# A change to a kernel

A Trainium2 kernel in raw Bass. Each change is traced through the code before it is run; then its result is given, and at the end why.

## The inputs

From the reference program:

~~~python
D_MODEL = 1024
BATCH = 1
SEQ = 1024
DEPTH = 1
PLE_DIM = 256
EPS = 1e-6
N_HEADS = 8
QK_NOPE = 64
QK_ROPE = 32
QK_HEAD = QK_NOPE + QK_ROPE
V_HEAD = 64
Q_LORA = 256
KV_LORA = 128
ROPE_THETA = 10000.0
Q_BLOCK = 128
ATTN_WIDTH = N_HEADS * V_HEAD
POOL_WINDOWS = (2, 4, 8, 16)
POOL_GROUPS = 4
POOL_WIDTH = 512
POOL_GROUP_DIM = POOL_WIDTH // POOL_GROUPS
N_EXPERTS = 32
TOP_K = 4
D_EXPERT = 1024
SWIGLU_ALPHA = 1.702
SWIGLU_LIMIT = 7.0
EXPERT_BLOCK = 128
IN_SPLITS = (Q_LORA, Q_LORA + KV_LORA, Q_LORA + KV_LORA + QK_ROPE,
             Q_LORA + KV_LORA + QK_ROPE + POOL_WIDTH)
IN_PROJ_WIDTH = Q_LORA + KV_LORA + QK_ROPE + POOL_WIDTH + 2 * D_MODEL
kernel_name = "hybrid_mla_pool_moe_ple_block"
~~~

The reference program's inputs, by name, type and shape:

~~~text
x: float32 [1, 1024, 1024]
p: float32 [1, 1, 1024, 256]
positions: int32 [1, 1024]
g_mix: float32 [1, 1024]
w_in: float32 [1, 1024, 2976]
g_q_lat: float32 [1, 256]
w_q_b: float32 [1, 256, 768]
g_kv_lat: float32 [1, 128]
w_kv_b: float32 [1, 128, 1024]
g_q_head: float32 [1, 96]
g_k_nope: float32 [1, 64]
g_k_rope: float32 [1, 32]
w_pool: float32 [1, 4, 128, 128]
pool_scale: float32 [1, 512]
w_attn_out: float32 [1, 512, 1024]
w_pool_out: float32 [1, 512, 1024]
w_o: float32 [1, 1024, 1024]
g_ffn: float32 [1, 1024]
w_router: float32 [1, 1024, 32]
b_router: float32 [1, 32]
w_gate_up: float32 [1, 32, 1024, 2048]
b_gate_up: float32 [1, 32, 2048]
w_down: float32 [1, 32, 1024, 1024]
b_down: float32 [1, 32, 1024]
g_ple: float32 [1, 1024]
w_ple_gate: float32 [1, 1024, 1024]
w_ple: float32 [1, 256, 1024]
~~~

## The kernel

This version passes the check below. Parts that the changes do not touch are left out, as marked.

~~~python
from contextlib import ExitStack
import numpy as np
import concourse.bass as bass
from concourse import mybir
ALU = mybir.AluOpType
ACT = mybir.ActivationFunctionType
AX = mybir.AxisListType
F32 = mybir.dt.float32
BF16 = mybir.dt.bfloat16
I32 = mybir.dt.int32
U32 = mybir.dt.uint32
P = 128
# ... lines 13 to 16 left out
TOP_K = 4
POOL_WINDOWS = (2, 4, 8, 16)
NEG = -1e30
BANK = 512
WIDTHS = (160, 156, 152, 148, 144, 140, 136, 132, 128)
WIDTH = WIDTHS[0]
# ... lines 23 to 37 left out
def nothing(n, b):
    pass
def pair_loop(eng, tiles, body, first=0):
# ... lines 41 to 43 left out
def view(arena, start, *dims):
    flat = arena[:, start:start + int(np.prod(dims))]
    if len(dims) == 1:
        return flat
    names = "abc"[:len(dims)]
    return flat.rearrange(
        f"p ({' '.join(names)}) -> p {' '.join(names)}", **{n: d for n, d in zip(names, dims)})
def build(nc, x, p, positions, g_mix, w_in, g_q_lat, w_q_b, g_kv_lat, w_kv_b, g_q_head, g_k_nope,
          g_k_rope, w_pool, pool_scale, w_attn_out, w_pool_out, w_o, g_ffn, w_router, b_router,
          w_gate_up, b_gate_up, w_down, b_down, g_ple, w_ple_gate, w_ple, out):
    S, D = x.shape[1:]
    T = S // P
    K = D // P
# ... lines 57 to 67 left out
    E = w_router.shape[2]
    FF = w_down.shape[2]
    KF = FF // P
# ... lines 71 to 76 left out
    ROWS = S * TOP_K
# ... lines 78 to 84 left out
    y_dram = nc.dram_tensor("expert_rows", [S * TOP_K + WIDTH, D], F32).ap()
    item_dram = nc.dram_tensor("items", [ITEM_ROWS, ITEM_FIELDS], I32).ap()
    with ExitStack() as top:
        def sb(name, shape, dt=F32, ctx=top):
            return ctx.enter_context(nc.sbuf_tensor(name, shape, dt))
# ... lines 90 to 92 left out
        arena_a = sb("arena_a", [P, 8192])
# ... lines 94 to 105 left out
        def wait_value(eng, sem, value):
            if not isinstance(value, int):
                value = eng.to_reg(value)
                eng.wait_ge(always, 1)
            eng.wait_ge(sem, value)
# ... lines 111 to 129 left out
            def sem(n):
                if n not in sems:
                    sems[n] = ctx.enter_context(nc.semaphore(f"{name}_{n}"))
                return sems[n]
# ... lines 134 to 136 left out
        def front():
            ctx, sem = stage("front")
            PAD = POOL_WINDOWS[-1]
            with ctx:
# ... lines 141 to 190 left out
                with nc.Block() as block:
                    @block.sync
                    def _(sp):
                        sp.dma_start(xt[0], x2d[0:P, :]).then_inc(sem("x0"), 16)
                        sp.dma_start(gain_row[:, :], g_mix[0].partition_broadcast(P)).then_inc(sem("gain"), 16)
# ... lines 196 to 213 left out
                    def _(pool):
# ... lines 215 to 227 left out
                        pool.dma_start(g_qh, g_q_head[0].partition_broadcast(P)).then_inc(sem("g_small"), 16)
                        pool.dma_start(g_kn, g_k_nope[0].partition_broadcast(P)).then_inc(sem("g_small"), 16)
                        pool.dma_start(g_kr, g_k_rope[0].partition_broadcast(P)).then_inc(sem("g_small"), 16)
# ... lines 231 to 241 left out
                        pool.sem_inc(sem("rotated"), 2)
# ... lines 243 to 493 left out
                    def _(dve):
# ... lines 495 to 500 left out
                        def angles():
# ... lines 502 to 519 left out
                            for part in (c1, c2, c3):
                                dve.wait_ge(sem("v"), v)
                                dve.scalar_tensor_tensor(ang, turns, -part, ang, ALU.mult, ALU.add).then_inc(sem("v"), 1)
                                dve.scalar_tensor_tensor(ang_c, turns_c, -part, ang_c, ALU.mult, ALU.add).then_inc(sem("v"), 1)
# ... lines 524 to 575 left out
                        def windows(n):
# ... lines 577 to 583 left out
                            for j in range(G):
                                into, lo = sums[j % 2], 2 * shift - 1
# ... lines 586 to 591 left out
                            for g, window in enumerate(POOL_WINDOWS):
                                first = PAD + (window if n == 0 else 0)
# ... lines 594 to 626 left out
        def attend():
            ctx, sem = stage("att")
            with ctx:
# ... lines 630 to 646 left out
                with nc.Block() as block:
# ... lines 648 to 652 left out
                    def _(pool):
# ... lines 654 to 665 left out
                        pool.sem_inc(sem("fetched"), 1)
# ... lines 667 to 682 left out
                    def _(pe):
# ... lines 684 to 691 left out
                        def scores(h, b, s):
# ... lines 693 to 696 left out
                            width = (s + 1) * P
# ... lines 698 to 754 left out
                    def _(act):
                        def keep_q(h, b):
                            for j, (src, dst, half) in enumerate(fills(h, b)):
                                wait_value(act, sem("qk_psum"), 4 * h + (j + 1))
                                act.activation(dst[0:HD, half * BANK:(half + 1) * BANK], turn[half][0:HD, :], ACT.Copy).then_inc(sem("qk_kept"), 1)
# ... lines 760 to 844 left out
        def merge():
            ctx, sem = stage("merge")
            with ctx:
# ... lines 848 to 854 left out
                with nc.Block() as block:
                    @block.sync
                    def _(sp):
# ... lines 858 to 861 left out
                        def load(c, b):
                            s = sem(f"w{b}")
                            sp.dma_start(wga[b], w_in[:, columns(GATE_A, c)].rearrange("(k p) n -> p k n", p=P)).then_inc(s, 16)
                            sp.dma_start(wgp[b], w_in[:, columns(GATE_P, c)].rearrange("(k p) n -> p k n", p=P)).then_inc(s, 16)
                            sp.dma_start(wya[b], w_attn_out[:, columns(0, c)].rearrange("(k p) n -> p k n", p=P)).then_inc(s, 16)
                            sp.dma_start(wyp[b], w_pool_out[:, columns(0, c)].rearrange("(k p) n -> p k n", p=P)).then_inc(s, 16)
# ... lines 868 to 877 left out
                    def _(pe):
# ... lines 879 to 891 left out
                        for n in (0, 1):
                            for j, (src, kk) in enumerate(((attnT, KA), (mixedT, KO))):
                                for k in range(kk):
                                    m = pe.matmul(banks[4 * n + 2 + j][:, :], wy_first[j][:, k, :], src[:, k, n * BANK:(n + 1) * BANK],
                                                  start=(k == 0), stop=(k == kk - 1))
                            m.then_inc(sem("psum_full"), 1)
                        with pe.Fori(0, K // 2 - 1) as i:
# ... lines 899 to 902 left out
                    def _(act):
# ... lines 904 to 909 left out
                        with act.Fori(0, K // 2 - 1) as i:
# ... lines 911 to 914 left out
                    def _(dve):
# ... lines 916 to 927 left out
                        with dve.Fori(0, K // 2 - 1) as i:
# ... lines 929 to 932 left out
                    def _(pool):
                        def column(c, b):
                            for n in (0, 1):
                                wait_value(pool, sem("psum_read"), 2 * c + (n + 1))
                                pool.tensor_tensor(mT[:, bass.ds(c, 1), n * BANK:(n + 1) * BANK].rearrange("p o s -> p (o s)"),
                                                   prod[n][0], prod[n][1], ALU.add).then_inc(sem("merged"), 1)
                        pair_loop(pool, K, column)
        CW = 4 * P
        CT = CW // P
# ... lines 942 to 944 left out
        wd = view(arena_w, 2 * K * FF, KF, D)
        w_gu_here = [top.enter_context(nc.semaphore(f"w_gu{c}")) for c in range(CH)]
        w_dn_here = top.enter_context(nc.semaphore("w_dn"))
        def load_gate_up(eng, e, c):
            for w, at in ((wg, c * CW), (wu, FF + c * CW)):
                eng.dma_start(w[c], w_gate_up[bass.ds(e, 1)][:, :, at:at + CW].rearrange("o (k p) n -> p (o k) n", p=P)).then_inc(w_gu_here[c], 16)
        def load_down(eng, e):
            eng.dma_start(wd, w_down[bass.ds(e, 1)].rearrange("o (k p) n -> p (o k) n", p=P)).then_inc(w_dn_here, 16)
        REST = WIDTH - P
        xg = view(arena_a, 0, D)
        QUARTERS = P // REST
        QW = D // QUARTERS
        xq = view(arena_a, D, QW)
        idx_a = view(arena_m, 11 * WIDTH + 32, 1).bitcast(I32)
        idx_b = view(arena_m, 11 * WIDTH + 33, 1).bitcast(I32)
        idx_q = view(arena_m, 11 * WIDTH + 34, 1).bitcast(I32)
        rows_listed, rows_here, rows_split = (top.enter_context(nc.semaphore(n)) for n in ("rows_listed", "rows_here", "rows_split"))
        h2_quarters = h2_dram.rearrange("s (q w) -> (s q) w", w=QW)
        def gather_rows(pool, slot, i):
            pool.dma_start(idx_a, list_dram[bass.ds(slot, P), :]).then_inc(rows_listed, 16)
            for q in range(QUARTERS):
                pool.dma_start(idx_b[q * REST:(q + 1) * REST, :], list_dram[bass.ds(slot + P, REST), :]).then_inc(rows_listed, 16)
            wait_value(pool, rows_listed, 80 * i)
            pool.tensor_scalar(idx_q, idx_b, float(QUARTERS), quarter[:, :], ALU.mult, ALU.add).then_inc(rows_split, 1)
            pool.indirect_dma_start(xg, None, h2_dram, bass.IndirectOffsetOnAxis(idx_a, 0)).then_inc(rows_here, 16)
            wait_value(pool, rows_split, i)
            pool.indirect_dma_start(xq, None, h2_quarters, bass.IndirectOffsetOnAxis(idx_q, 0)).then_inc(rows_here, 16)
        tok = view(arena_h, 5120, T).bitcast(I32)
        part = view(arena_h, 5130, 1)
        base = view(arena_h, 5536, E)
        start_e = view(arena_h, 6048, E)
        dst = [view(arena_h, 5576 + 4 * b, TOP_K).bitcast(I32) for b in (0, 1)]
        tokb = [view(arena_h, 5584 + b, 1).bitcast(I32) for b in (0, 1)]
        top_all = view(arena_h, 5632, T, 8)
        slot_all, e_all, row_all = (view(arena_a, 7168 + T * TOP_K * j, T, TOP_K) for j in range(3))
        scattered, idx_here = (top.enter_context(nc.semaphore(n)) for n in ("scattered", "idx_here"))
        def route():
            ctx, sem = stage("route")
            with ctx:
                w_out = view(arena_w, 2 * K * FF, K, D)
                xt = [view(arena_a, D * b, D) for b in (0, 1)]
                x1 = [view(arena_a, D * (2 + b), D) for b in (0, 1)]
                h2 = [view(arena_a, D * (4 + b), D) for b in (0, 1)]
                junk = view(arena_a, D * 6, D)
# ... lines 989 to 997 left out
                idxf = view(arena_h, 5200, TOP_K)
                onehot = view(arena_h, 5248, TOP_K, E)
                taken = view(arena_h, 5376, TOP_K, E)
                slot_e = view(arena_h, 5504, E)
                destf = view(arena_h, 5568, TOP_K)
# ... lines 1003 to 1008 left out
                with nc.Block() as block:
                    @block.sync
                    def _(sp):
                        sp.dma_start(gain_row[:, :], g_ffn[0].partition_broadcast(P)).then_inc(sem("gain"), 16)
# ... lines 1013 to 1015 left out
                        sp.dma_start(b_r, b_router[0].partition_broadcast(P)).then_inc(sem("w_r"), 16)
# ... lines 1017 to 1019 left out
                        sp.sem_inc(sem("rows_free"), 2)
                        for n in range(T):
# ... lines 1022 to 1026 left out
                            sp.dma_start(x1_dram[n * P:(n + 1) * P, :], x1[b]).then_inc(sem("stored"), 16)
                            sp.dma_start(h2_dram[n * P:(n + 1) * P, :], h2[b]).then_inc(sem("stored"), 16)
                            sp.wait_ge(sem("stored"), 32 * n + 32)
                            sp.sem_inc(sem("rows_free"), 1)
# ... lines 1031 to 1033 left out
                    def _(pool):
                        pool.memset(zeros, 0).then_inc(sem("zeros"), 1)
                        pool.iota(tok, pattern=[[P, T]], base=0, channel_multiplier=1).then_inc(sem("consts"), 1)
                        pool.iota(part, pattern=[[1, 1]], base=0, channel_multiplier=1,
# ... lines 1038 to 1051 left out
                        def fetch(n, b):
                            if not isinstance(n, int):
                                wait_value(pool, sem("x1_psum"), n - 1)
                            pool.tensor_copy(mts[b], mT[:, :, bass.ds(n * P, P)]).then_inc(sem("fetched"), 1)
                        def scatter(n, b, last=False):
                            pool.tensor_copy(tokb[b], tok[:, bass.ds(n, 1)]).then_inc(sem("tokb"), 1)
                            wait_value(pool, sem("dst"), n + 1)
                            wait_value(pool, sem("tokb"), n + 1)
                            for j in range(TOP_K):
                                pool.indirect_dma_start(list_dram, bass.IndirectOffsetOnAxis(dst[b][:, j:j + 1], 0), tokb[b], None
                                                        ).then_inc(scattered, 16)
                            if not last:
                                wait_value(pool, scattered, 64 * n + 64)
                                pool.sem_inc(sem("dst_free"), 1)
                        pool.sem_inc(sem("dst_free"), 2)
# ... lines 1067 to 1069 left out
                        with pool.Fori(0, T // 2 - 1) as i:
# ... lines 1071 to 1074 left out
                        pool.wait_ge(sem("stored"), 32 * T)
                        pool.wait_ge(idx_here, 2)
                        pool.indirect_dma_start(xg, None, h2_dram, bass.IndirectOffsetOnAxis(idx_a, 0)).then_inc(rows_here, 16)
                        pool.indirect_dma_start(xq, None, h2_quarters, bass.IndirectOffsetOnAxis(idx_q, 0)).then_inc(rows_here, 16)
                    @block.tensor
                    def _(pe):
                        def project(n, b, between):
# ... lines 1082 to 1086 left out
                            for part in range(4):
                                j = part // 2
                                for k in range(part % 2 * K // 2, (part % 2 + 1) * K // 2):
                                    m = pe.matmul(banks[2 * b + j][:, :], tile[:, k, :], w_out[:, k, j * BANK:(j + 1) * BANK],
                                                  start=(k == 0), stop=(k == K - 1))
                                if part == 3:
                                    m.then_inc(sem("x1_psum"), 1)
                                if between and part:
                                    between[part - 1](n - 1, 1 - b)
# ... lines 1096 to 1112 left out
                        with pe.Fori(0, T // 2 - 1) as i:
# ... lines 1114 to 1127 left out
                    def _(act):
# ... lines 1129 to 1137 left out
                        with act.Fori(0, T // 2 - 1) as i:
# ... lines 1139 to 1145 left out
                    def _(dve):
# ... lines 1147 to 1154 left out
                        then(dve.tensor_scalar(start_e, iota_e[:, :], float(S), None, ALU.mult))
# ... lines 1156 to 1158 left out
                        def norm(n, b):
# ... lines 1160 to 1162 left out
                            for j in (0, 1):
                                half = slice(j * BANK, (j + 1) * BANK)
# ... lines 1165 to 1178 left out
                        def choose(n, b, last=False):
# ... lines 1180 to 1189 left out
                            dve.tensor_copy(top_all[:, bass.ds(n, 1), :].rearrange("p o e -> p (o e)"), top8)
                            step(3, dve.tensor_copy(idxf, idx8[:, 0:TOP_K]))
                            step(4, dve.tensor_tensor(onehot, iota_e[:, :].unsqueeze(1).broadcast_to([P, TOP_K, E]),
                                                      idxf.unsqueeze(2).broadcast_to([P, TOP_K, E]), ALU.is_equal))
# ... lines 1194 to 1199 left out
                            step(6, dve.tensor_tensor(taken, onehot, slot_e.unsqueeze(1).broadcast_to([P, TOP_K, E]), ALU.mult))
# ... lines 1201 to 1206 left out
                            dve.tensor_copy(slot_all[:, bass.ds(n, 1), :].rearrange("p o k -> p (o k)"), destf)
                            dve.tensor_copy(e_all[:, bass.ds(n, 1), :].rearrange("p o k -> p (o k)"), idxf)
# ... lines 1209 to 1212 left out
                        with dve.Fori(0, T // 2 - 1) as i:
# ... lines 1214 to 1223 left out
        pT = view(arena_w, 22 * D, KP, S)
        emb = view(arena_a, 0, T, D)
        emb_made, emb_kept = (top.enter_context(nc.semaphore(n)) for n in ("emb_made", "emb_kept"))
        def embed(pe, n, pair):
            for j, bank in enumerate(pair):
                for k in range(KP):
                    m = pe.matmul(bank[:, :], pT[:, k, n * P:(n + 1) * P], w_emb[:, k, j * BANK:(j + 1) * BANK],
                                  start=(k == 0), stop=(k == KP - 1))
            m.then_inc(emb_made, 1)
        def experts():
            ctx, sem = stage("ex")
            with ctx:
                y_a = view(arena_a, 2 * D, D)
                y_b = view(arena_a, 3 * D, 2, P)
                xT = view(arena_a, 4 * D, K, WIDTH)
                actT = view(arena_a, 4 * D + K * WIDTH, KF, WIDTH)
                gc, sg, gs = ([view(arena_m, WIDTH * (2 * j + b), WIDTH) for b in (0, 1)] for j in range(3))
                uc = [view(arena_m, WIDTH * (8 + j), WIDTH) for j in range(3)]
                bias = view(arena_m, 11 * WIDTH, 3 * K)
                expo = view(arena_h, 5696, T, TOP_K)
# ... lines 1244 to 1248 left out
                NW = len(WIDTHS)
                lo = view(arena_h, 6084, 1)
                bounds = view(arena_h, 6128, NW)
                ranked = view(arena_h, 6096, E)
                wider = view(arena_a, 7168 + 3 * P, NW, E)
                key, cls, oh, first, shift_e, nit = (view(arena_a, 7840 + E * j, E) for j in range(6))
                ahead, items_ahead = (view(arena_h, at, E, E) for at in (6144, 7168))
                oh_all = view(arena_h, 6144, T * TOP_K, E)
                fields = view(arena_h, 6016, ITEM_FIELDS)
                fields_i = view(arena_h, 6032, ITEM_FIELDS).bitcast(I32)
                yT = view(arena_m, 12 * WIDTH, K, P)
# ... lines 1260 to 1281 stand in the diff
                        sp.dma_start(items[:, :], item_dram.rearrange("(o i) f -> o (i f)", o=1)).then_inc(sem("table"), 16)
# ... lines 1283 to 1295 stand in the diff
                        pool.tensor_copy(tokb[1], tok[:, T - 1:T]).then_inc(sem("tokb"), 1)
                        pool.wait_ge(sem("tokb"), 1)
                        for j in range(TOP_K):
                            pool.indirect_dma_start(list_dram, bass.IndirectOffsetOnAxis(dst[1][:, j:j + 1], 0), tokb[1], None
                                                    ).then_inc(scattered, 16)
                        pool.wait_ge(scattered, 64 * T)
                        pool.wait_ge(sem("table"), 32)
                        n = n_items(pool)
                        with pool.Fori(0, n) as i:
                            wait_value(pool, sem("x_psum"), 2 * i + 2)
                            gather_rows(pool, field(pool, i + 1, 1, 0, SLOTS - P), i + 1)
                        wait_value(pool, rows_here, 32 * n + 32)
                    @block.tensor
                    def _(pe):
                        def turn_x(i, rest):
                            wait_value(pe, rows_here, 32 * i + 32)
                            if not isinstance(i, int):
                                wait_value(pe, sem("y_kept"), 3 * i)
                            if rest:
                                for h in (0, 1):
                                    pe.transpose(x_rest[:, h * P:(h + 1) * P], xq[:, h * P:(h + 1) * P], ident[:, :])
                            for j, bank in enumerate(x_bank):
                                for h in range(4):
# ... lines 1319 to 1325 stand in the diff
                                during(f, 0)
                                c, at = f // CT, (f % CT) * P
                                if f % CT == 0:
                                    wait_value(pe, w_gu_here[c], 32 * i + 32)
                                if f >= 3:
                                    wait_value(pe, sem("gu_read"), KF * i + (f - 2))
                                for w, to in ((wg, 0), (wu, WIDTH)):
                                    for k in range(K):
# ... lines 1334 to 1340 stand in the diff
                                return pe.matmul(DN[d % 2][:, 0:width], wd[:, k, d * P:(d + 1) * P], actT[:, k, 0:width],
                                                 start=(k == 0), stop=(k == KF - 1), skip_group_check=True)
                            wait_value(pe, w_dn_here, 16 * i + 16)
                            for k in range(KF - 1):
                                wait_value(pe, sem("act"), KF * i + (k + 1))
                                part(0, k)
                            for k in range(KF // 2):
                                part(1, k)
                            wait_value(pe, sem("act"), KF * i + KF)
                            part(0, KF - 1).then_inc(sem("dn_psum"), 1)
                            for k in range(KF // 2, KF):
                                m = part(1, k)
                            m.then_inc(sem("dn_psum"), 1)
                            wait_value(pe, sem("xT_last"), i + 2)
                            turn_y(K * i + 1, 0, width > P)
                            for d in range(2, K):
                                during(d, 1)
                                wait_value(pe, sem("yT"), K * i + d)
                                for k in range(KF):
                                    m = part(d, k)
                                m.then_inc(sem("dn_psum"), 1)
                                if d == 5:
                                    wait_value(pe, sem("y_kept"), 3 * i + 4)
# ... lines 1364 to 1369 stand in the diff
                            if rest and d % 4 == 3:
                                h = d // 4
                                pe.transpose(YB[:, h * P:(h + 1) * P], yR[:, 4 * h:4 * h + 4, :].rearrange("p k t -> p (k t)"), ident[:, :])
                            pe.transpose(YA[:, at], yT[:, d, :], ident[:, :]).then_inc(sem("y_psum"), 1)
                        def item(i, width):
                            gate_up(i, width)
                            turn_x(i + 1, width > P)
                            down(i, width)
                        bounds = []
                        def read_bound(step, in_down):
                            if in_down or step >= KF - 3:
                                j = len(bounds)
# ... lines 1382 to 1398 stand in the diff
                            for j in range(4):
                                m = pe.transpose(bank[:, j * P:(j + 1) * P], p_rows[:, 4 * half + j, k * P:(k + 1) * P], ident[:, :])
                            m.then_inc(sem("p_psum"), 1)
                        pe.wait_ge(sem("pT"), KP)
                        embed(pe, 0, (GU[0], GU[1]))
                    @block.scalar
                    def _(act):
                        def keep_x(i):
                            wait_value(act, sem("x_psum"), 2 * i + 1)
                            act.activation(xT[:, 0:4, 0:P], TX[:, :].rearrange("p (k t) -> p k t", t=P), ACT.Copy).then_inc(sem("xT_first"), 1)
                            if isinstance(i, int) and i == 0:
                                act.wait_ge(sem("x_psum"), 2)
# ... lines 1411 to 1421 stand in the diff
                                at = slice(half * BANK, (half + 1) * BANK)
                                act.activation(y_a[:, at], YA[:, :], ACT.Copy).then_inc(sem("y_kept"), 1)
                            act.activation(y_b.rearrange("p h c -> p (h c)"), YB[:, 0:2 * P], ACT.Copy).then_inc(sem("y_kept"), 1)
                            row = 0 if isinstance(i, int) else field(act, i, 2, 0, ROWS)
                            wait_value(act, sem("y_kept"), 3 * i + 6)
                            act.dma_start(y_dram[bass.ds(row, P), :], y_a).then_inc(sem("stored"), 16)
                            for h in (0, 1):
                                to = y_dram[bass.ds(row + P, REST), h * BANK:(h + 1) * BANK]
                                act.dma_start(to.rearrange("r (j c) -> j r c", c=P), y_b[:, h, :]).then_inc(sem("stored"), 16)
                        act.wait_ge(sem("shifted"), 1)
                        act.activation(expo, expo, ACT.Exp).then_inc(sem("expo"), 1)
                        act.sem_inc(sem("stored"), 48)
                        act.sem_inc(sem("y_kept"), 3)
# ... lines 1435 to 1443 stand in the diff
                        def keep_x(i):
                            wait_value(dve, sem("x_psum"), 2 * i + 2)
                            dve.tensor_copy(xT[:, 4:8, 0:P], x_bank[1][:, :].rearrange("p (k t) -> p k t", t=P)).then_inc(sem("xT_last"), 1)
                        done = [0]
                        def then(instruction):
                            instruction.then_inc(sem("chain"), 1)
                            done[0] += 1
                            dve.wait_ge(sem("chain"), done[0])
                        def item_table():
# ... lines 1453 to 1456 left out
                            dve.tensor_scalar(ranked[:, 0:1], cnt[:, 0:1], float(S), None, ALU.add)
                            for j in range(1, (S + WIDTH - 1) // WIDTH):
                                then(dve.scalar_tensor_tensor(nit, cnt, float(j * WIDTH), nit, ALU.is_gt, ALU.add))
                            for j, w in enumerate(WIDTHS[1:]):
# ... lines 1461 to 1467 left out
                            dve.tensor_reduce(bounds, wider, AX.X, ALU.add)
                            dve.tensor_tensor(items_ahead, ahead, nit.unsqueeze(1).broadcast_to([P, E, E]), ALU.mult)
                            then(dve.tensor_tensor(ahead, ahead, cnt.unsqueeze(1).broadcast_to([P, E, E]), ALU.mult))
                            dve.tensor_reduce(first, items_ahead, AX.X, ALU.add)
                            then(dve.tensor_reduce(row_e, ahead, AX.X, ALU.add))
                            then(dve.tensor_scalar(chunk, first, part, -1.0, ALU.subtract, ALU.mult))
                            then(dve.tensor_tensor(oh, chunk, nit, ALU.is_lt))
                            then(dve.scalar_tensor_tensor(oh, chunk, 0.0, oh, ALU.is_ge, ALU.mult))
                            dve.tensor_scalar(fields[:, 3:4], bounds[:, 0:1], 2.0, None, ALU.max)
                            then(dve.tensor_tensor(of_item, of_expert, oh.unsqueeze(1).broadcast_to([P, 4, E]), ALU.mult))
                            then(dve.tensor_reduce(item, of_item, AX.X, ALU.add))
                            then(dve.tensor_scalar(lo, item[:, 1:2], float(WIDTH), None, ALU.mult))
                            dve.tensor_copy(fields[:, 0:1], item[:, 0:1])
                            dve.scalar_tensor_tensor(fields[:, 1:2], item[:, 0:1], float(S), lo, ALU.mult, ALU.add)
                            dve.tensor_tensor(fields[:, 2:3], item[:, 3:4], lo, ALU.add)
                            for j in range(1, NW):
                                then(dve.scalar_tensor_tensor(fields[:, 3 + j:4 + j], fields[:, 2 + j:3 + j], 1.0, bounds[:, j:j + 1],
                                                              ALU.add, ALU.max))
                            dve.tensor_copy(fields_i, fields).then_inc(sem("fields"), 1)
                        def gates_and_rows():
                            dve.wait_ge(sem("expo"), 1)
                            then(dve.tensor_reduce(esum, expo, AX.X, ALU.add))
                            then(dve.reciprocal(ersum, esum))
                            then(dve.tensor_tensor(gates_all[:, :, :], expo, ersum.unsqueeze(2).broadcast_to([P, T, TOP_K]), ALU.mult))
                            then(dve.tensor_tensor(shift_e, row_e, start_e, ALU.subtract))
                            then(dve.tensor_tensor(oh_all, iota_e[:, :].unsqueeze(1).broadcast_to([P, T * TOP_K, E]),
                                                   e_all.rearrange("p t k -> p (t k)").unsqueeze(2).broadcast_to([P, T * TOP_K, E]), ALU.is_equal))
                            then(dve.tensor_tensor(oh_all, oh_all, shift_e.unsqueeze(1).broadcast_to([P, T * TOP_K, E]), ALU.mult))
# ... lines 1496 to 1502 stand in the diff
                            dve.tensor_copy(bias[:, 2 * KF:2 * KF + K], bias_dn[:, bass.ds(e * K, K)]).then_inc(sem("bias"), 1)
                            wait_value(dve, sem("bias"), i + 1)
                            def swiglu(f):
                                wait_value(dve, sem("sg"), KF * i + (f + 1))
                                dve.tensor_tensor(gs[f % 2], gc[f % 2], sg[f % 2], ALU.mult).then_inc(sem("gs"), 1)
# ... lines 1508 to 1514 stand in the diff
                                                  ALU.add, ALU.min).then_inc(sem("gu_read"), 1)
                                if f:
# ... lines 1517 to 1522 stand in the diff
                                    wait_value(dve, sem("y_psum"), K * i + 1)
                                dve.tensor_scalar(yR[:, d, :], DN[d % 2][:, P:WIDTH], bias[:, 2 * KF + d:2 * KF + d + 1], None, ALU.add)
                                dve.tensor_scalar(yT[:, d, :], DN[d % 2][:, 0:P], bias[:, 2 * KF + d:2 * KF + d + 1], None, ALU.add
                                                  ).then_inc(sem("yT"), 1)
                            wait_value(dve, sem("yT"), K * i + (K + 1))
                        dve.memset(yR[:, :, :], 0.0)
                        dve.memset(yT[:, :, :], 0.0).then_inc(sem("yT"), 1)
                        dve.tensor_tensor(expo, top_all[:, :, 0:TOP_K], top_all[:, :, 0:1].broadcast_to([P, T, TOP_K]),
                                          ALU.subtract).then_inc(sem("shifted"), 1)
                        item_table()
# ... lines 1533 to 1541 stand in the diff
                            dve.tensor_copy(pT[:, k, half * BANK:(half + 1) * BANK], bank[:, :]).then_inc(sem("pT"), 1)
        def combine():
            ctx, sem = stage("comb")
            with ctx:
                w_gate = view(arena_h, 0, K, D)
                yg = [[view(arena_w, D * (4 * b + j), D) for j in range(TOP_K)] for b in (0, 1)]
                x1, xn, outt, xnT_flat = ([view(arena_w, D * (8 + 2 * j + b), D) for b in (0, 1)] for j in range(4))
                x2 = [view(arena_w, D * (16 + b), D) for b in range(3)]
                sig, junk = view(arena_w, D * 19, D), view(arena_m, 0, D)
                dst = [view(arena_w, D * 20 + 4 * b, TOP_K).bitcast(I32) for b in (0, 1)]
                gts = [view(arena_w, D * 20 + 8 + 4 * b, TOP_K) for b in (0, 1)]
# ... lines 1553 to 1556 left out
                halves = [slice(j * BANK, (j + 1) * BANK) for j in (0, 1)]
                def pieces(n):
                    if n < T - 1:
                        return halves
                    return [halves[0], slice(BANK, BANK + BANK // 2), slice(BANK + BANK // 2, D)]
                def gate_into(n, j, part):
                    bank = gate_banks[n % 2][j] if j < 2 else gate_banks[(n + 1) % 2][0]
                    return bank[:, 0:part.stop - part.start]
                xnT = [view(arena_w, D * (14 + b), K, P) for b in (0, 1)]
                with nc.Block() as block:
                    @block.sync
                    def _(sp):
                        def load(n):
                            if n >= 2:
                                sp.wait_ge(sem("summed"), n - 1)
                            sp.dma_start(x1[n % 2], x1_dram[n * P:(n + 1) * P, :]).then_inc(sem(f"x{n % 2}"), 16)
                        load(0)
                        sp.wait_ge(sem("y0_3"), 16)
                        load(1)
                        load(2)
                        for n in range(T):
                            if n + 3 < T:
                                load(n + 3)
                            for j, part in enumerate(pieces(n)):
                                sp.wait_ge(sem("out"), 2 * n + j + 1)
                                sp.dma_start(out2d[n * P:(n + 1) * P, part], outt[n % 2][:, part]).then_inc(sem(f"stored{n % 2}"), 16)
# ... lines 1583 to 1585 left out
                    def _(pool):
                        for n in range(T):
# ... lines 1588 to 1593 left out
                            for j in range(TOP_K):
                                pool.indirect_dma_start(yg[b][j], None, y_dram[0:ROWS, :], bass.IndirectOffsetOnAxis(dst[b][:, j:j + 1], 0)
                                                        ).then_inc(sem(f"y{b}_{j}"), 16)
                    @block.vector
                    def _(dve):
                        def sum_rows(n):
# ... lines 1600 to 1603 left out
                            for j in range(TOP_K):
                                last = j == TOP_K - 1
                                dve.wait_ge(sem(f"y{b}_{j}"), 16 * (n // 2 + 1))
                                if j:
                                    dve.wait_ge(sem("part"), 3 * n + j)
                                dve.scalar_tensor_tensor(x2[n % 3], yg[b][j], gts[b][:, j:j + 1], x1[b] if j == 0 else x2[n % 3],
                                                         ALU.mult, ALU.add).then_inc(sem("summed" if last else "part"), 1)
# ... lines 1611 to 1615 left out
                        def keep(n):
                            dve.wait_ge(sem("xnT_psum"), n + 1)
                            dve.tensor_copy(xnT_flat[n % 2][:, halves[1]], TB[1][:, :]).then_inc(sem("xnT_dve"), 1)
                        def finish(n):
# ... lines 1620 to 1622 left out
                            if n >= 2:
                                dve.wait_ge(sem(f"stored{b}"), 32 * (n // 2))
                            for j, part in enumerate(pieces(n)):
                                dve.wait_ge(sem("sig"), 2 * n + j + 1)
                                dve.tensor_tensor(outt[b][:, part], emb[:, n, part], sig[:, part], ALU.mult).then_inc(sem("gated"), 1)
                                dve.wait_ge(sem("gated"), 2 * n + j + 1)
                                dve.tensor_tensor(outt[b][:, part], outt[b][:, part], x2[n % 3][:, part], ALU.add).then_inc(sem("out"), 1)
# ... lines 1630 to 1643 left out
                    def _(act):
# ... lines 1645 to 1651 left out
                        def keep(n):
                            act.wait_ge(sem("xnT_psum"), n + 1)
                            act.activation(xnT_flat[n % 2][:, halves[0]], TB[0][:, :], ACT.Copy).then_inc(sem("xnT_act"), 1)
                        def keep_embedding(n):
                            act.wait_ge(emb_made, n + 1)
                            for half, bank in zip(halves, emb_banks[n]):
                                act.activation(emb[:, n, half], bank[:, :], ACT.Copy).then_inc(emb_kept, 1)
                        def gate(n):
                            if n:
                                act.wait_ge(sem("out"), 2 * n)
                            for j, part in enumerate(pieces(n)):
                                act.wait_ge(sem("gate_psum"), 2 * n + j + 1)
                                act.activation(sig[:, part], gate_into(n, j, part), ACT.Sigmoid).then_inc(sem("sig"), 1)
# ... lines 1665 to 1681 left out
                    def _(pe):
# ... lines 1683 to 1694 left out
                        def gate(n, j):
                            part = pieces(n)[j]
                            if j == 2:
                                pe.wait_ge(sem("sig"), 2 * n)
                            for k in range(K):
                                m = pe.matmul(gate_into(n, j, part), xnT[n % 2][:, k, :], w_gate[:, k, part],
# ... lines 1701 to 1728 left out
INS = ["x", "p", "positions", "g_mix", "w_in", "g_q_lat", "w_q_b", "g_kv_lat", "w_kv_b", "g_q_head",
       "g_k_nope", "g_k_rope", "w_pool", "pool_scale", "w_attn_out", "w_pool_out", "w_o", "g_ffn",
       "w_router", "b_router", "w_gate_up", "b_gate_up", "w_down", "b_down", "g_ple", "w_ple_gate", "w_ple"]
# ... lines 1732 to 1745 left out
~~~

## The check

Each version is built for the chip and then run in the instruction-level simulator with its race detector on. The run must end, and the outputs must be finite and agree with the reference within bounds. A version can fail by a data race, a semaphore race, a deadlock, NaN or inf, wrong values, a read of memory that it has not written, or a refusal by the build. The simulator fills memory that was never written with NaN and refuses most reads of bytes that still belong to an earlier tile.

## Change 1, to the kernel above

~~~diff
--- before.py
+++ after.py
@@ -1260,22 +1260,30 @@
                 yR = view(arena_m, 12 * WIDTH + K * P, K, REST)
                 GU, TX, DN, YA, YB = banks[0:3], banks[3], banks[4:6], banks[6], banks[7]
                 x_rest, x_bank = YB, (TX, YA)
-                p_bank = (TX, GU[2], DN[0], DN[1])
+                bias_row = view(arena_a, 6656, D)
+                halves = [slice(j * BANK, (j + 1) * BANK) for j in (0, 1)]
+                NARROW = len(WIDTHS) - 2
+                p_bank = (TX, GU[2], YA, YB)
                 def field(eng, i, f, lo, hi):
                     where = i * ITEM_FIELDS + f
                     return eng.value_load(items[0:1, bass.ds(where, 1)], min_val=lo, max_val=hi)
+                def first_narrow(eng):
+                    return field(eng, 0, 3 + NARROW, NARROW + 2, E + S * TOP_K // WIDTH)
                 def n_items(eng):
                     return field(eng, 0, 2 + len(WIDTHS), E, E + S * TOP_K // WIDTH)
                 with nc.Block() as block:
                     @block.sync
                     def _(sp):
-                        def load(i):
+                        def load(i, is_narrow=False):
                             e = field(sp, i, 0, 0, E - 1)
                             for c in range(CH):
-                                wait_value(sp, sem("gu_psum"), KF * i + (CT * c + CT - KF))
+                                wait_value(sp, sem("gu_psum"), KF * i + (CT * c + CT))
                                 load_gate_up(sp, e, c)
                             wait_value(sp, sem("dn_psum"), K * i)
                             load_down(sp, e)
+                            if is_narrow:
+                                wait_value(sp, sem("y_kept"), 3 * i + 3)
+                                sp.dma_start(bias_row, b_down[0][bass.ds(e, 1)].partition_broadcast(P).rearrange("p o d -> p (o d)")).then_inc(sem("bias_row"), 16)
                         sp.wait_ge(sem("fields"), 1)
                         sp.dma_start(item_dram, fields_i[0:ITEM_ROWS, :]).then_inc(sem("table"), 16)
                         sp.wait_ge(sem("table"), 16)
@@ -1283,13 +1291,19 @@
                         load_down(sp, 0)
                         sp.wait_ge(sem("table"), 32)
                         load(1)
+                        sp.sem_inc(sem("bias_row"), 32)
                         sp.wait_ge(sem("dests"), 1)
                         sp.dma_start(view(arena_h, 0, K, D), w_ple_gate.rearrange("(k p) n -> p k n", p=P)).then_inc(sem("ple"), 16)
                         sp.dma_start(w_emb, w_ple.rearrange("(k p) n -> p k n", p=P)).then_inc(sem("ple"), 16)
                         sp.dma_start(p_rows, p2d.rearrange("(t p) n -> p t n", p=P)).then_inc(sem("ple"), 16)
                         sp.dma_start(gain_row[:, :], g_ple[0].partition_broadcast(P)).then_inc(sem("ple"), 16)
-                        with sp.Fori(2, n_items(sp)) as i:
+                        narrow = first_narrow(sp)
+                        with sp.Fori(2, narrow) as i:
                             load(i)
+                            sp.sem_inc(sem("bias_row"), 16)
+                        with sp.Fori(narrow, n_items(sp)) as i:
+                            load(i, True)
+                        wait_value(sp, sem("bias_row"), 16 * n_items(sp))
                         sp.wait_ge(sem("ple"), 64)
                     @block.gpsimd
                     def _(pool):
@@ -1319,7 +1333,7 @@
                                     d = 4 * j + h
                                     m = pe.transpose(bank[:, h * P:(h + 1) * P], xg[:, d * P:(d + 1) * P], ident[:, :])
                                 m.then_inc(sem("x_psum"), 1)
-                        def gate_up(i, width, during=nothing):
+                        def gate_up(i, width, during=nothing, pending=True):
                             wait_value(pe, sem("xT_first"), 2 * i + 2)
                             wait_value(pe, sem("xT_last"), i + 1)
                             for f in range(KF):
@@ -1334,7 +1348,7 @@
                                         m = pe.matmul(GU[f % 3][:, to:to + width], w[c][:, k, at:at + P], xT[:, k, 0:width],
                                                       start=(k == 0), stop=(k == K - 1), skip_group_check=True)
                                 m.then_inc(sem("gu_psum"), 1)
-                                if f == 0:
+                                if f == 0 and pending:
                                     turn_y(K * i, K - 1, True)
                         def down(i, width, during=nothing):
                             def part(d, k):
@@ -1364,6 +1378,21 @@
                                 if d == 4:
                                     wait_value(pe, sem("xT_first"), 2 * i + 4)
                                 turn_y(K * i + d, d - 1, width > P)
+                        def down_rows(i):
+                            def part(j, k):
+                                return pe.matmul(DN[j][:, :], actT[:, k, 0:P], wd[:, k, halves[j]], start=(k == 0), stop=(k == KF - 1))
+                            wait_value(pe, w_dn_here, 16 * i + 16)
+                            wait_value(pe, sem("y_kept"), 3 * i + 3)
+                            for k in range(KF - 1):
+                                wait_value(pe, sem("act"), KF * i + (k + 1))
+                                part(0, k)
+                            for k in range(KF // 2):
+                                part(1, k)
+                            wait_value(pe, sem("act"), KF * i + KF)
+                            part(0, KF - 1).then_inc(sem("dn_psum"), K // 2)
+                            for k in range(KF // 2, KF):
+                                m = part(1, k)
+                            m.then_inc(sem("dn_psum"), K // 2)
                         def turn_y(before, d, rest):
                             wait_value(pe, sem("yT"), before + 1)
                             at = slice((d % 4) * P, (d % 4 + 1) * P)
@@ -1382,17 +1411,23 @@
                                 if j == 0:
                                     pe.wait_ge(sem("table"), 32)
                                 bounds.append(field(pe, 0, 3 + j, j + 2, E + S * TOP_K // WIDTH))
+                        pe.sem_inc(sem("gu_psum"), KF)
                         turn_x(0, True)
                         gate_up(0, WIDTH, read_bound)
                         turn_x(1, True)
                         down(0, WIDTH, read_bound)
                         n = bounds[-1]
-                        for first, end, width in zip([1] + bounds[:-1], bounds, WIDTHS):
+                        for first, end, width in zip([1] + bounds[:-2], bounds[:-1], WIDTHS):
                             with pe.Fori(first, end) as i:
                                 item(i, width)
-                        turn_y(K * n, K - 1, True)
+                        turn_y(K * bounds[NARROW], K - 1, True)
+                        with pe.Fori(bounds[NARROW], n) as i:
+                            gate_up(i, P, pending=False)
+                            turn_x(i + 1, False)
+                            down_rows(i)
                         pe.wait_ge(sem("ple"), 64)
                         wait_value(pe, sem("xT_first"), 2 * n + 2)
+                        wait_value(pe, sem("xT_last"), n + 1)
                         wait_value(pe, sem("gu_read"), KF * n)
                         for q, bank in enumerate(p_bank):
                             half, k = q // 2, q % 2
@@ -1411,11 +1446,17 @@
                                 act.activation(xT[:, 4:8, 0:P], x_bank[1][:, :].rearrange("p (k t) -> p k t", t=P), ACT.Copy).then_inc(sem("xT_last"), 1)
                             act.activation(xT[:, :, P:WIDTH].rearrange("p (j h) r -> p h j r", h=2),
                                            x_rest[:, 0:2 * P].rearrange("p (h j r) -> p h j r", h=2, r=REST), ACT.Copy).then_inc(sem("xT_first"), 1)
-                        def expert_item(i):
+                        def expert_item(i, is_narrow=False):
                             for f in range(KF):
                                 wait_value(act, sem("gc"), KF * i + (f + 1))
                                 act.activation(sg[f % 2], gc[f % 2], ACT.Sigmoid, scale=SWIGLU_ALPHA).then_inc(sem("sg"), 1)
                             keep_x(i + 1)
+                            if is_narrow:
+                                row = field(act, i, 2, 0, ROWS)
+                                wait_value(act, sem("y_kept"), 3 * i + 6)
+                                for lo, hi in ((0, 48), (48, 96), (96, P)):
+                                    act.dma_start(y_dram[bass.ds(row + lo, hi - lo), :], y_a[lo:hi, :]).then_inc(sem("stored"), 16)
+                                return
                             wait_value(act, sem("stored"), 48 * i + 48)
                             for half in (0, 1):
                                 wait_value(act, sem("y_psum"), K * i + (4 * half + 5))
@@ -1435,9 +1476,11 @@
                         keep_x(0)
                         expert_item(0)
                         act.wait_ge(sem("table"), 32)
-                        n = n_items(act)
-                        with act.Fori(1, n) as i:
+                        narrow, n = first_narrow(act), n_items(act)
+                        with act.Fori(1, narrow) as i:
                             expert_item(i)
+                        with act.Fori(narrow, n) as i:
+                            expert_item(i, True)
                         wait_value(act, sem("stored"), 48 * n + 48)
                     @block.vector
                     def _(dve):
@@ -1496,7 +1539,7 @@
                             then(dve.tensor_reduce(row_all.rearrange("p t k -> p (t k)"), oh_all, AX.X, ALU.add))
                             then(dve.tensor_tensor(row_all, row_all, slot_all, ALU.add))
                             dve.tensor_copy(dest_all[:, :, :], row_all).then_inc(sem("dests"), 1)
-                        def expert_item(i):
+                        def expert_item(i, is_narrow=False):
                             e = 0 if isinstance(i, int) else field(dve, i, 0, 0, E - 1)
                             dve.tensor_copy(bias[:, 0:KF], bias_gu[:, bass.ds(e * (2 * KF), KF)])
                             dve.tensor_scalar(bias[:, KF:2 * KF], bias_gu[:, bass.ds(e * (2 * KF) + KF, KF)], 1.0, None, ALU.add)
@@ -1508,7 +1551,7 @@
                                 wait_value(dve, sem("gs"), KF * i + (f + 1))
                                 dve.scalar_tensor_tensor(actT[:, f, :], uc[f % 3], 1.0 - SWIGLU_LIMIT, gs[f % 2], ALU.max, ALU.mult).then_inc(sem("act"), 1)
                             for f in range(KF):
-                                wait_value(dve, sem("gu_psum"), KF * i + (f + 1))
+                                wait_value(dve, sem("gu_psum"), KF * i + (f + 1 + KF))
                                 bank = GU[f % 3]
                                 dve.tensor_scalar(gc[f % 2], bank[:, 0:WIDTH], bias[:, f:f + 1], SWIGLU_LIMIT, ALU.add, ALU.min).then_inc(sem("gc"), 1)
                                 dve.tensor_scalar(uc[f % 3], bank[:, WIDTH:2 * WIDTH], bias[:, KF + f:KF + f + 1], 1.0 + SWIGLU_LIMIT,
@@ -1517,6 +1560,14 @@
                                     swiglu(f - 1)
                             swiglu(KF - 1)
                             keep_x(i + 1)
+                            if is_narrow:
+                                wait_value(dve, sem("bias_row"), 16 * i + 16)
+                                wait_value(dve, sem("stored"), 48 * i + 48)
+                                for j in (0, 1):
+                                    wait_value(dve, sem("dn_psum"), K * i + K // 2 * (j + 1))
+                                    dve.tensor_tensor(y_a[:, halves[j]], DN[j][:, :], bias_row[:, halves[j]], ALU.add).then_inc(sem("y_kept"), 1 + j)
+                                wait_value(dve, sem("y_kept"), 3 * i + 6)
+                                return
                             for d in range(K):
                                 wait_value(dve, sem("dn_psum"), K * i + (d + 1))
                                 if d == 0:
@@ -1533,9 +1584,11 @@
                         expert_item(0)
                         gates_and_rows()
                         dve.wait_ge(sem("table"), 32)
-                        n = n_items(dve)
-                        with dve.Fori(1, n) as i:
+                        narrow, n = first_narrow(dve), n_items(dve)
+                        with dve.Fori(1, narrow) as i:
                             expert_item(i)
+                        with dve.Fori(narrow, n) as i:
+                            expert_item(i, True)
                         for q, bank in enumerate(p_bank):
                             half, k = q // 2, q % 2
                             dve.wait_ge(sem("p_psum"), q + 1)
~~~

### Trace

1. Hunks in order.
- Names: `bias_row` at arena_a 6656, `halves`, `NARROW` = 7; `p_bank` becomes TX, GU[2], YA, YB; `first_narrow` is field 10.
- SP: gu_psum thresholds rise by KF. Narrow items also DMA `b_down` into `bias_row`, on a new semaphore; the loop is split.
- PE: `pending` flag, `down_rows` into full DN[0] and DN[1], `sem_inc(gu_psum, KF)`, eight wide loops, one `turn_y`, one narrow loop, and an extra xT_last wait.
- ACT: narrow items only issue three y_a stores.
- DVE: gu_psum wait +KF; narrow items add bias_row to DN and write y_a; the loop is split.

2. Space at 6656. With K = KF = 8 and WIDTH = 160, xT is 4096..5376 and actT is 5376..6656. bias_row is 6656..7680, inside 8192. It overlaps slot_all, e_all and row_all (7168..7264) and the start of `wider` (7552..7840). Are those still live? `first_narrow` is at least 9, and the DMA for item i follows `y_kept >= 3*i + 3`, so items 0..8 are finished. DVE ran `item_table` and `gates_and_rows` before item 1, so the last readers are done. Some declarations (1244 to 1248) are left out, so other tenants of 6656..7168 cannot be excluded from the print. A 2048-word tile such as p_rows does not fit there.

3. Loop bounds. NW = 9, so bounds are fields 3..11. `read_bound` runs for f = 5, 6, 7 and d = 2..7, which is nine reads. `zip([1] + bounds[:-2], bounds[:-1], WIDTHS)` gives eight loops, widths 160..132. `bounds[7]` is field 10, matching `field(eng, 0, 3 + NARROW, ...)`; n is field 11. The `ADD, max` chain makes n at least bounds[7] + 1. PE, SP, ACT and DVE all split at the same index.

4. gu_psum. PE adds 8 first. DVE item 0, f = 0 waits for 9, which needs the first matmul group. Item 1, f = 0 waits for 17, after item 0's eight. SP `load(1)`, c = 0 waits for 8 + 4 + 0 = 12, which is four groups of item 0, as before. Every printed waiter moved by KF. The preload is a sequencer increment, but it covers no data; each threshold still needs its matmul increment. Closed.

5. bias_row count. SP adds 32 after load(1), 16 per wide item and 16 per narrow DMA. After item i the total is 16i + 16. With narrow = 9, items 2..8 bring it to 144, and the DMA for item 9 makes 160 = 16·9 + 16. All earlier additions are needed, so only the complete DMA satisfies the wait. The DMA for item 10 waits `y_kept >= 33`, which comes after DVE read the row for item 9. So two DMAs never share the count in flight. The final wait is 16n, the exact total. The Trainium skill warns that a DMA semaphore must be 0 at first DMA use; here it is 144. `act.sem_inc(sem("stored"), 48)` precedes DMAs on `stored` in a version that passed this check, so the check accepts the form, though the hardware warning remains.

6. Hand-over, b = bounds[7]. The last wide item b-1 leaves yT at 1 + 8b. `turn_y(K * bounds[NARROW], K - 1, True)` waits for exactly that and raises y_psum to 8b + 1. ACT for item b-1, half 1, waits for K*(b-1) + 9 = 8b + 1. Satisfied before `gate_up(b, P, pending=False)`, so there is no cycle. Could `turn_x(b+1)` overwrite YA before ACT copied it? It waits `y_kept >= 3b + 3`, which is the preload of 3 plus items 0..b-1. Closed.

7. DN reuse. `down_rows(b)` waits `y_kept >= 3b + 3`; DVE's old DN reads precede yT, which precedes the last transpose and the copy. In later narrow items DVE itself raises y_kept after reading DN. The two accumulation groups lie in different banks, so neither start clears the other's bits. Output shape is [128 tokens, 512]; actT[:, k, 0:P] contracts FF on partitions with wd[:, k, half]. 512 fp32 columns is one bank. Group checking is on here and off in `down`; `embed` likewise writes whole GU banks after skipped groups there, and each old group ended with stop. Closed.

8. dn_psum. The old rate is 8 per item; now 4 and 4. DVE waits for 8i + 4 for DN[0] and 8i + 8 for DN[1], and SP waits for 8i for item i-1. Matmuls complete in program order, as the Trainium skill's TensorE page says, so these match. Is `then_inc(..., K // 2)` on a matmul, and 2 on a DVE add, buildable? The skill's constraint list says compute semaphores go by 1. No printed passing compute instruction uses more; `sem_inc` values are sequencer work. Whether the builder refuses a larger immediate is not shown. This stays open as a build risk rather than a proven fault.

9. y_a and stores. DVE item i waits `stored >= 48*i + 48`: preload 48 plus three DMAs for each of items 0..i-1. Thus old y_a readers are finished. y_kept then rises by 1 and 2 to 3i + 6, which ACT awaits before issuing 48, 48 and 32 rows, total 128. Wide stores spill over following rows; the next item's stores come later through stored, DVE and y_kept, so the overwrite order holds. A narrow item has at most 128 rows computed, as width P did before. The highest row is below ROWS + 160.

10. DVE operands: DN in PSUM and bias_row in SBUF give one PSUM input; output y_a is SBUF. The bias source broadcasts [1, D] to [P, 1, D], then flattens, provided `b_down` still carries its leading depth dim; lines that might rebind it are left out.

11. xT and actT. Narrow `turn_x(i+1)` follows gate_up's waits for xT_first 2i + 2 and xT_last i + 1, covering TX, YA and YB. ACT's rest copy reads old but written YB; those 32 columns are unused by matmuls at width 128. DVE writes actT for i+1 only after `dn_psum` 8i + 8. GU reuse for f = 0, 1 and 2 is covered by the `act` wait in down_rows. Closed.

12. SP cycle test. Bias i waits for item i-1, whose weights and bias were already issued. Gate weights for i+1 are issued after y_kept for item i-1, which item i does not block. No cycle.

13. Tail. p transposes write TX, GU[2], YA and YB. The waits xT_first 2n + 2, xT_last n + 1 and gu_read 8n cover their readers. DN may still be read by DVE, but it has left p_bank. pT (arena_w 22D..24D) overlaps wd, and DVE writes it after dn_psum 8n. Closed.

14. Weighing. No race, cycle or value error follows from the printed lines. The riskiest new access is bias_row over retired route data and across items, closed by `wait_value(sp, sem("y_kept"), 3 * i + 3)`. The remaining doubts are the compute increments above 1 and the omitted declarations. The forecast is a pass.

Verdict before the run: it passes the check (chance of passing: 80 in 100).

### Result

The version passed the check. It also gave the right result on a Trainium2 chip.

## Why change 1 passed

A near version failed with a data race:

~~~text
PsumBankConflict: PSUM bank conflict (core 0): PE WRITE(bank6) and the earlier DVE READ(bank6) both use PSUM bank 6, partitions 0-31, and nothing orders them: the earlier instruction is DVE instruction #2345 and engine PE is only synchronized with DVE instructions through #2344.
Prior Instruction I-9304 : DVE TensorCopy wait:S[ex_x_psum]>=R[DVE_tmp_9300] out=[dt.float32@arena_a_set+4736:[[8192, 128], [160, 4], [1, 128]]] in=[dt.float32@bank6_set:[[512, 128], [1, 512]]]  update:S[ex_xT_last]++1
[cut]
~~~

From that version to this one:

~~~diff
--- before.py
+++ after.py
@@ -1428,4 +1428,5 @@
                         pe.wait_ge(sem("ple"), 64)
                         wait_value(pe, sem("xT_first"), 2 * n + 2)
+                        wait_value(pe, sem("xT_last"), n + 1)
                         wait_value(pe, sem("gu_read"), KF * n)
                         for q, bank in enumerate(p_bank):
~~~

The place most easily broken is the tail, where `p_bank` now includes `YA`, that is `banks[6]`. After the last narrow item, DVE's `keep_x(n)` still copies `x_bank[1]` (`YA`) into xT. Nothing in `down_rows` waits for that copy: its `act` wait of `KF * i + KF` is met by the instruction of `swiglu(KF - 1)`, printed just before `keep_x(i + 1)`. `gu_read` at `KF * n` is earlier still, `xT_first` is raised by ACT, and the `ple` wait concerns DMAs. The wide `down` does wait `sem("xT_last"), i + 2`, and a following narrow item waits in `gate_up`, but the last narrow item has no successor.

The line that closes it is `wait_value(pe, sem("xT_last"), n + 1)`. keep_x(0) to keep_x(n) raise that semaphore n + 1 times, so the value needs the final copy.

The near version lacks only this line. Its message names a DVE TensorCopy that reads bank6 and updates `ex_xT_last`, against a PE write to bank6, with PE synchronized only through DVE #2344 while the copy is #2345. The PE instruction is not named; it is likely the first p transpose into `YA`. The rule, that two engines on one bank and quadrant must be ordered, stands in the message and in the Trainium skill's PSUM page. Before the change `p_bank` held DN banks instead of YA and YB.

The trace in hindsight. Step 13 decided it: it names "xT_last n + 1" among the waits that cover the readers of the p banks, though it does not say that this wait alone covers YA. The recounted values hold: 144 and 160 in step 5, 8b + 1 in step 6, 48 + 48 + 32 = 128 in step 9. The result settles step 8's doubt: the build took `K // 2` on a matmul and `1 + j` on a DVE add, and the chip gave the right result. It also accepts `bias_row` starting from a nonzero count in this run. Steps 2 and 10 left open the omitted declarations and a possible rebinding of `b_down`; the pass shows neither did harm.

To carry over. When scratch banks are reassigned after a loop and the last loop body drops a wait, list each bank's last reader per engine and find a wait that covers this very reader, such as one on the semaphore that it raises, at its final count.
